# A change to a kernel

A Trainium2 kernel in raw Bass. Each change is traced through the code before it is run; then its result is given, and at the end why.

## The inputs

From the reference program:

~~~python
D_MODEL = 1024
BATCH = 1
SEQ = 512
DEPTH = 2
D_MIX = D_MODEL
SSD_HEADS = 8
SSD_HEAD_DIM = 64
SSD_WIDTH = SSD_HEADS * SSD_HEAD_DIM
SSD_GROUPS = 2
SSD_STATE = 128
SSD_CONV = 4
SSD_CHUNK = 128
SSD_CONV_DIM = SSD_WIDTH + 2 * SSD_GROUPS * SSD_STATE
MLA_HEADS = 4
MLA_Q_LORA = 256
MLA_KV_LORA = 128
MLA_NOPE = 64
MLA_ROPE = 32
MLA_V = 64
MLA_QK = MLA_NOPE + MLA_ROPE
MLA_WIDTH = MLA_HEADS * MLA_V
ROPE_BASE = 10000.0
MOBA_HEADS = 4
MOBA_HEAD_DIM = 64
MOBA_WIDTH = MOBA_HEADS * MOBA_HEAD_DIM
MOBA_BLOCK = 256
MOBA_TOPK = 3
Q_BLOCK = 128
REL_BUCKETS = 32
REL_MAX_DIST = 128
N_EXPERTS = 16
N_EXPERT_GROUPS = 4
EXPERTS_PER_GROUP = N_EXPERTS // N_EXPERT_GROUPS
TOPK_GROUPS = 1
TOPK_EXPERTS = 2
D_EXPERT = 512
EPS = 1e-6
IN_SIZES = (SSD_WIDTH, SSD_CONV_DIM, SSD_HEADS, MLA_Q_LORA, MLA_KV_LORA, MLA_ROPE, MOBA_WIDTH, MOBA_WIDTH, MOBA_WIDTH)
N_IN = sum(IN_SIZES)
kernel_name = "hybrid_ssd_mla_moba_moe_block"
~~~

The reference program's inputs, by name, type and shape:

~~~text
x: float32 [1, 512, 1024]
c: float32 [1, 1024]
ada_w: float32 [2, 1024, 6144]
ada_b: float32 [2, 6144]
norm_mix_g: float32 [2, 1024]
norm_ffn_g: float32 [2, 1024]
w_in: float32 [2, 1024, 2728]
ssd_conv_w: float32 [2, 4, 1024]
ssd_conv_b: float32 [2, 1024]
ssd_dt_bias: float32 [2, 8]
ssd_a_log: float32 [2, 8]
ssd_d: float32 [2, 8]
ssd_norm_g: float32 [2, 512]
mla_q_norm_g: float32 [2, 256]
mla_w_uq: float32 [2, 256, 384]
mla_kv_norm_g: float32 [2, 128]
mla_w_ukv: float32 [2, 128, 512]
mla_q_gain: float32 [2, 96]
mla_k_gain: float32 [2, 96]
mla_out_g: float32 [2, 256]
moba_q_gain: float32 [2, 64]
moba_k_gain: float32 [2, 64]
moba_out_g: float32 [2, 256]
rel_bias: float32 [32, 4]
w_out: float32 [2, 1024, 1024]
router_w: float32 [1024, 16]
router_bias: float32 [16]
moe_w_gate: float32 [2, 16, 1024, 512]
moe_w_up: float32 [2, 16, 1024, 512]
moe_w_down: float32 [2, 16, 512, 1024]
~~~

## The kernel

This version passes the check below. Parts that the changes do not touch are left out, as marked.

~~~python
from contextlib import ExitStack
import numpy as np
import concourse.bass as bass
from concourse import mybir
F32 = mybir.dt.float32
F32R = mybir.dt.float32r
I32 = mybir.dt.int32
ACT = mybir.ActivationFunctionType
ALU = mybir.AluOpType
AX = mybir.AxisListType
P = 128
S, D, DEPTH = 512, 1024, 2
T = S // P
KD = D // P
NH, HP, NST = 8, 64, 128
NIN = 2728
MH, DQ, DN, DR, DV = 4, 96, 64, 32, 64
NE, DE = 16, 512
NOV = 7
NTL = NE + 1
# ... lines 21 to 24 left out
Z0, DT0, CQ0, CKV0, KR0, MQ0, MK0, MV0, NPROJ = 0, 512, 520, 776, 904, 936, 1192, 1448, 1704
C_ID, C_TRI, C_NEG, C_STR, C_ONE, C_MASK = 0, 128, 256, 384, 512, 640
# ... lines 27 to 42 left out
    half = DR // 2
# ... lines 44 to 69 left out
class Counted:
    def __init__(self, eng, sem):
        self.eng, self.sem, self.n = eng, sem, 0
    def __call__(self, ins):
# ... lines 74 to 80 stand in the diff
        address[name] = -(-nc.sbuf_base // 32) * 32
        return ctx.enter_context(nc.sbuf_tensor(name, shape, dt))
    sems = []
    def sem(name):
        sems.append(ctx.enter_context(nc.semaphore(name)))
        return sems[-1]
    x = sb("x", [P, T, D])
    mod = sb("mod", [P, 6 * D])
    gain = sb("gain", [P, D])
    actT = sb("actT", [P, KD, S])
    cst = sb("cst", [P, C_N])
    biasm = sb("biasm", [P, MH, S])
    rw = sb("rw", [P, KD, NE])
    rbias = sb("rbias", [P, NE])
    csil = sb("csil", [P, KD])
    prow = sb("prow", [64, P])
    pcol = sb("pcol", [P, 64])
    hpar = sb("hpar", [P, 3, NH])
# ... lines 99 to 103 left out
    ring = sb("ring", [P, 3, 4096])
# ... lines 105 to 108 left out
    def view(off, *dims, of=work):
        n = int(np.prod(dims))
        v = of[:, off:off + n]
        if len(dims) == 2:
            return v.rearrange("p (a b) -> p a b", a=dims[0])
        if len(dims) == 3:
            return v.rearrange("p (a b c) -> p a b c", a=dims[0], b=dims[1])
        return v
    proj = view(0, T, NPROJ)
# ... lines 118 to 120 left out
    s0 = 10944
# ... lines 122 to 137 left out
    sq = view(s0 + 1536, 1536)
    rtmp = view(s0 + 3584, 4, 320)
# ... lines 140 to 145 stand in the diff
    cqT = actT[:, 0:3, :]
    qrow = actT[:, 3:6, :].rearrange("p a b -> p (a b)").rearrange("p (t n) -> p t n", t=T)
    slots = [ring[:, n, :] for n in range(3)] + [view(4096 * n, 4096) for n in range(3)]
# ... lines 149 to 162 left out
    IN_ORDER = (1, 2, 3, 0, 4, 5)
# ... lines 164 to 171 left out
    u, au, ex, y1, r1, dt, dta = (sv(8 + 32 * k, 32) for k in range(7))
    eac, tend, cd, lny = (sv(264 + 32 * k, 32) for k in range(4))
    cums = sv(740, 64)
    acs, tot = cums[:, 0:32], cums[:, 32:64]
    ealog = sv(392, 8)
    ss_c, rs_c = sv(400, 8), sv(408, 8)
# ... lines 178 to 199 left out
    ps = [ctx.enter_context(nc.psum_tensor(f"ps{n}", [P, 512], F32)) for n in range(8)]
# ... lines 201 to 206 left out
    ones = cst[:, C_ONE:C_ONE + P]
    epsc = cst[:, C_EPS:C_EPS + 1]
    par = sem("small_params_loaded")
    gain_ld = sem("gain_loaded")
    next_ld = [sem(f"next_ada_block{b}_loaded") for b in range(4)]
# ... lines 212 to 217 stand in the diff
    slot_ld = [sem(f"slot{n}_loaded") for n in range(6)]
    vch = sem("vector_step")
# ... lines 220 to 226 stand in the diff
    pcol_sb = sem("params_in_columns")
    xss = sem("x_squares_summed")
    g_used = sem("gain_used")
# ... lines 230 to 237 left out
    silu_dn = sem("conv_silu_done")
    sp_u = sem("dt_abs_done")
    sp_e = sem("dt_exp_done")
    sp_y = sem("dt_one_plus_exp_done")
    sp_l = sem("dt_log_done")
# ... lines 243 to 247 left out
    c_ss = sem("latent_squares_summed")
# ... lines 249 to 272 left out
    qkv_ps = sem("mla_qkv_in_psum")
# ... lines 274 to 307 left out
    xt_ev = sem("expert_tokens_columns_out")
# ... lines 309 to 311 left out
    gu_ps = sem("gate_up_in_psum")
    sil = sem("gate_silu_done")
    hid_dn = sem("hidden_done")
# ... lines 315 to 333 left out
# ... lines 334 to 340 stand in the diff
            if b == 3:
                sp.wait_ge(next_ps, 1)
            src = A["ada_w"][bass.ds(layer, 1), :, 512 * b:512 * b + 512].rearrange("l (k p) n -> p (l k) n", p=P)
            sp.dma_start(slots[where[b]].rearrange("p (k n) -> p k n", k=KD), src).then_inc(next_ld[b], 16)
    def first_ada_bias(sp, layer):
        sp.dma_start(mod[:, 0:2 * D], A["ada_b"][bass.ds(layer, 1), 0:2 * D].broadcast_to([P, 2 * D])).then_inc(next_b, 16)
    def first_ada_sums(pe, where, banks):
        for b, bank in enumerate(banks):
            pe.wait_ge(next_ld[b], 16)
            w = slots[where[b]].rearrange("p (k n) -> p k n", k=KD)
            for k in range(KD):
                mm = pe.matmul(ps[bank][:, :], csil[:, k:k + 1].to_broadcast([P, P]), w[:, k, :],
                               start=k == 0, stop=k == KD - 1)
            mm.then_inc(next_ps, 1)
    def first_ada_out(v, banks):
        v.wait_ge(next_b, 16)
        for b, bank in enumerate(banks):
            v.wait_ge(next_ps, b + 1)
            m_ = mod[:, 512 * b:512 * b + 512]
            v.tensor_tensor(m_, ps[bank][:, :], m_, ALU.add).then_inc(next_ev, 1)
    bias_rows = view(1024, MH, 640)
    with nc.Block() as block:
# ... lines 363 to 398 left out
        def _(a):
            a.wait_ge(acc_ps, 1)
            a.activation(csil[:], ps[5][:, 0:KD], ACT.Silu).then_inc(ach, 1)
            for h in range(MH):
                a.wait_ge(acc_ps, h + 2)
                a.activation(bias_rows[:, h, 0:512], ps[h][:, :], ACT.Copy).then_inc(ach, 1)
# ... lines 405 to 446 stand in the diff
        def at_layer(ap, names="a n"):
            return ap[bass.ds(L, 1)]
# ... lines 449 to 474 stand in the diff
                        (A["mla_q_norm_g"][bass.ds(L, 1)].rearrange("l (f p) -> (l f) p", p=P), 40, 2, P),
                        (A["mla_kv_norm_g"][bass.ds(L, 1)].rearrange("l (f p) -> (l f) p", p=P), 42, 1, P),
                        (A["ssd_norm_g"][bass.ds(L, 1)].rearrange("l (f p) -> (l f) p", p=P), 43, 4, P),
                        (A["mla_out_g"][bass.ds(L, 1)].rearrange("l (f p) -> (l f) p", p=P), 47, 2, P),
                        (A["moba_out_g"][bass.ds(L, 1)].rearrange("l (f p) -> (l f) p", p=P), 49, 2, P),
# ... lines 480 to 505 stand in the diff
                def load_expert(n, j, number):
                    w, k = ((w_gate, KD), (w_up, KD), (w_down, 4))[j]
# ... lines 508 to 521 stand in the diff
# ... lines 522 to 525 left out
                    for j in range(2):
                        sp.wait_ge(gu_ps, 2 * (e - 2) + 1 + j)
                        load_expert(3 * (e % 2) + j, j, number)
                    if e >= 3:
                        sp.wait_ge(y_ps, 2 * (e - 3) + 2)
# ... lines 531 to 544 stand in the diff
                        sp.wait_ge(turn, i + 1)
                        eid = sp.value_load(ctl[0:1, bass.ds(i + 2, 1)], min_val=0, max_val=NE - 1)
                        for j, (w, k) in enumerate(((w_gate, KD), (w_up, KD), (w_down, 4))):
# ... lines 548 to 575 stand in the diff
# ... lines 576 to 590 left out
                for i, b in enumerate(IN_ORDER):
                    wd = in_width[b]
                    w_parts = [in_part(b, half) for half in range(2)]
                    for t in range(T):
                        n = group_no[("in", b, t)]
                        bank_free(n)
                        for k in range(KD):
# ... lines 598 to 601 left out
                            for m, (w_, h_) in enumerate(((hi, hl), (lo, hh), (hi, hh))):
                                first_, last_ = k == 0 and m == 0, k == KD - 1 and m == 2
                                if b in (1, 2):
                                    mm = pe.matmul(ps[n % 2][:, :], w_[:, P * t:P * t + P], h_, start=first_, stop=last_)
# ... lines 606 to 623 stand in the diff
                for c in range(T):
# ... lines 625 to 638 left out
                    for g in range(2):
                        if c > 0:
                            pe.wait_ge(seg_dn, 2 * (c - 1) + g + 1)
                        for h in range(4):
                            col = 8 * c + 4 * g + h
                            pe.matmul(ps[4 + g][:, P * h:P * h + P], ident, negt, start=True, stop=False)
                            mm = pe.matmul(ps[4 + g][:, P * h:P * h + P], dta[:, col:col + 1].to_broadcast([P, P]), tri,
# ... lines 646 to 652 stand in the diff
# ... lines 653 to 658 left out
                    if c > 0:
                        pe.wait_ge(h_dn, c)
                        pe.wait_ge(y_dn, c)
                        for g in range(2):
                            mm = pe.matmul(ps[7][:, 256 * g:256 * g + 256], xbcT[:, 6 + g, cs],
                                           hst[:, 256 * g:256 * g + 256], start=True, stop=True)
# ... lines 665 to 677 stand in the diff
# ... lines 678 to 717 left out
                def pv(n):
# ... lines 719 to 722 left out
                    for k in range(t + 1):
                        v = kv[:, k, 128 * h + DN:128 * h + DN + DV] if h < MH else \
                            proj[:, k, MV0 + HP * (h - MH):MV0 + HP * (h - MH) + HP]
                        mm = pe.matmul(ps[6 + h % 2][:, DV * t:DV * t + DV], pT[:, n % 2, P * k:P * k + P], v,
# ... lines 727 to 736 stand in the diff
# ... lines 737 to 744 left out
# ... lines 745 to 751 stand in the diff
# ... lines 752 to 779 left out
# ... lines 780 to 786 stand in the diff
                        pe.matmul(ps[5][:, NE * t:NE * t + NE], stri if tt == t else ones,
# ... lines 788 to 796 left out
# ... lines 797 to 803 stand in the diff
# ... lines 804 to 850 left out
                with pe.Fori(0, NOV - 1) as i:
                    with pe.If(nov > i + 1):
# ... lines 853 to 871 left out
                        for b in range(2):
                            for k in range(4):
# ... lines 874 to 883 stand in the diff
                def x_squares(after_w_out):
                    for t in range(T):
                        if after_w_out:
                            a.wait_ge(wo_ev, 2 * t + 2)
# ... lines 888 to 911 left out
                a.activation(pcol[:], ps[2][:, 0:64], ACT.Copy).then_inc(pcol_sb, 1)
# ... lines 913 to 915 left out
# ... lines 916 to 921 stand in the diff
                        n = group_no[("in", b, t)]
                        a.wait_ge(acc_ps, n + 1)
# ... lines 924 to 930 left out
                        a.activation(dst, ps[n % 2][:, 0:in_width[b]], ACT.Silu if b == 0 else ACT.Copy
                                     ).then_inc(win_ev, 1)
# ... lines 933 to 954 stand in the diff
                a.activation(eac, acs, ACT.Exp).then_inc(cume, 1)
# ... lines 956 to 961 stand in the diff
# ... lines 962 to 964 left out
                    a.activation(xs[:, c % 2, :], ps[2][:, :], ACT.Copy).then_inc(xs_cp, 1)
# ... lines 966 to 969 left out
                    a.activation(bmcb[:, c % 2, :], ps[3][:, :], ACT.Copy).then_inc(bm_cp, 1)
# ... lines 971 to 976 stand in the diff
                                     accum_out=ss_y[:, 2 * c + g:2 * c + g + 1]).then_inc(ysq, 1)
                for t in range(T):
                    a.wait_ge(qkv_ps, 2 * t + 1)
                    a.activation(qrow[:, t, :], ps[4 + t % 2][:, 0:384], ACT.Copy).then_inc(qkv_ev, 1)
# ... lines 981 to 1082 left out
                with a.Fori(0, NOV - 1) as i:
                    with a.If(nov > i + 1):
# ... lines 1085 to 1091 left out
                        a.activation(hT, ps[4][:, :].rearrange("p (k n) -> p k n", k=4), ACT.Copy).then_inc(ov_he, 1)
            @block.vector
            def _(v):
# ... lines 1095 to 1105 stand in the diff
                        n = 2 * t + b
                        v.wait_ge(acc_ps, group_no[("out", b, t)] + 1)
# ... lines 1108 to 1120 left out
                def in_weights_lo(i):
                    for half in range(2):
                        raw, lo, hi = in_part(IN_ORDER[i], half)
                        v.wait_ge(in_w_hi, 2 * i + half + 1)
                        v.tensor_tensor(lo, raw, hi.bitcast(F32), ALU.subtract).then_inc(in_w_lo, 1)
                def h_rows(base, shift, scale):
# ... lines 1127 to 1133 stand in the diff
                        if base:
# ... lines 1135 to 1147 left out
                in_weights_lo(1)
# ... lines 1149 to 1155 stand in the diff
                    y_ = yt[:, f % 2, :]
                    step(v.tensor_scalar(y_, xbcT[:, f, 3:3 + S], pcol[:, 24 + f:25 + f], pcol[:, 32 + f:33 + f],
                                         ALU.mult, ALU.add))
                    for k in (2, 1, 0):
                        ins = v.scalar_tensor_tensor(y_, xbcT[:, f, k:k + S], pcol[:, 8 * k + f:8 * k + f + 1], y_,
                                                     ALU.mult, ALU.add)
                        if k:
# ... lines 1163 to 1199 stand in the diff
                                    ).then_inc(c_ev, 1)
# ... lines 1201 to 1256 left out
                for c in range(T):
# ... lines 1258 to 1264 stand in the diff
                    step(v.tensor_reduce(ss_h[:, col:col + 16], s_.rearrange("p (a n) -> p a n", a=16), AX.X, ALU.add))
                v.wait_ge(y_dn, 4)
# ... lines 1267 to 1279 stand in the diff
                sq4 = sq[:, 0:T * DR].rearrange("p (t n) -> p t n", t=T)
                step(v.tensor_tensor(sq4, kr, kr, ALU.mult))
# ... lines 1282 to 1288 stand in the diff
                    raw, lo, hi = out_part(b, half)
# ... lines 1290 to 1336 left out
                for n in range(8 * T):
# ... lines 1338 to 1344 left out
                        head_out(h - 1)
# ... lines 1346 to 1352 stand in the diff
                                     bc(rs_y[:, 8:12].unsqueeze(2), T, 256), ALU.mult))
                v.tensor_tensor(proj[:, :, MQ0:MQ0 + 256], proj[:, :, MQ0:MQ0 + 256],
                                bc(rs_y[:, 12:16].unsqueeze(2), T, 256), ALU.mult).then_inc(yn, 1)
                for j in range(KD):
                    v.wait_ge(yc_hi, j + 1)
                    v.scalar_tensor_tensor(yL[:, j, :], ps[2 + j % 4][:, :], pcol[:, 43 + j:44 + j],
# ... lines 1359 to 1364 stand in the diff
# ... lines 1365 to 1400 left out
# ... lines 1401 to 1407 stand in the diff
# ... lines 1408 to 1493 left out
                for t in range(T):
                    v.wait_ge(cg[t], 32)
                    step(v.scalar_tensor_tensor(x[:, t, :], chosen[:, 2 * t, :], w12[:, 0, t:t + 1], x[:, t, :],
# ... lines 1497 to 1504 stand in the diff
                def rstd(dst, src, width, done):
# ... lines 1506 to 1510 left out
                g.wait_ge(h_ps, 2 * T)
# ... lines 1512 to 1520 stand in the diff
                        g.wait_ge(y_dn, c)
                    else:
                        g.wait_ge(h_ps, 2 * T)
# ... lines 1524 to 1529 stand in the diff
# ... lines 1530 to 1603 left out
def kernel(**inputs):
# ... lines 1605 to 1607 left out
    arrays, aps = {}, {}
# ... lines 1609 to 1611 left out
        aps[name] = nc.dram_tensor(f"in_{name}", a.shape, mybir.dt.from_np(a.dtype), kind="ExternalInput").ap()
    cpack, bucket_oh = shape_constants()
    arrays["shape_constants"], arrays["bucket_one_hot"] = cpack, bucket_oh
    cp = nc.dram_tensor("shape_constants", cpack.shape, F32, kind="ExternalInput").ap()
    bo = nc.dram_tensor("bucket_one_hot", bucket_oh.shape, F32, kind="ExternalInput").ap()
    out = nc.dram_tensor("out", (1, S, D), F32, kind="ExternalOutput").ap()
# ... lines 1618 to 1623 stand in the diff
~~~

## The check

Each version is built for the chip and then run in the instruction-level simulator with its race detector on. The run must end, and the outputs must be finite and agree with the reference within bounds. A version can fail by a data race, a semaphore race, a deadlock, NaN or inf, wrong values, a read of memory that it has not written, or a refusal by the build. The simulator fills memory that was never written with NaN and refuses most reads of bytes that still belong to an earlier tile.

## Change 1, to the kernel above

~~~diff
--- before.py
+++ after.py
@@ -74,7 +74,7 @@
         ins.then_inc(self.sem, 1)
         self.n += 1
         self.eng.wait_ge(self.sem, self.n)
-def trunk(nc, A, out, cpack, bucket_oh, relv, hf_rows, y_rows):
+def trunk(nc, A, out, cpack, bucket_oh, relv, hf_rows, y_rows, mod_rows):
     ctx = ExitStack()
     address = {}
     def sb(name, shape, dt=F32):
@@ -140,6 +140,11 @@
     hrow = view(18432, 2, D)
     zeros = view(18688, 512)
     hfrow = view(12288, T, D)
+    ada_half = [ring[:, 0, 2048 * j:2048 * j + 2048].rearrange("p (k n) -> p k n", k=4) for j in range(2)]
+    ada_acc = [gain[:, 512 * j:512 * j + 512] for j in range(2)]
+    yt_sq = view(s0 + 6144, 512)
+    def ada_bias_row(m):
+        return biasm[32 * (m % 4):32 * (m % 4) + 1, m // 4, :]
     def h_row(base, t):
         return hfrow[:, t, :] if base else hrow[:, t % 2, :]
     ws = view(16384, 2, 512)
@@ -212,6 +217,12 @@
     next_b = sem("next_ada_bias_loaded")
     next_ps = sem("next_ada_in_psum")
     next_ev = sem("next_ada_block_out")
+    ada_ld = [sem(f"ada_half{j}_loaded") for j in range(2)]
+    ada_b_ld = sem("ada_bias_rows_loaded")
+    ada_sm = sem("ada_products_added")
+    ada_ps = sem("ada_row_in_psum")
+    ada_row = sem("ada_row_out")
+    row_st = sem("ada_rows_stored")
     modb_ld = sem("mod_bias_loaded")
     bias_ld = sem("attention_bias_loaded")
     zero_wr = sem("further_rows_zeroed")
@@ -220,7 +231,6 @@
     ach = sem("scalar_step")
     gch = sem("gpsimd_step")
     acc_ps = sem("acc_in_psum")
-    ada_ev = sem("ada_block_out")
     win_ev = sem("w_in_block_out")
     wo_ev = sem("w_out_block_out")
     pcol_ps = sem("params_transposed")
@@ -334,7 +344,7 @@
     cdn = sem("token_tile_combined")
     first, last = sems[0].num, sems[-1].num
     assert last - first == len(sems) - 1
-    ADA_AT_START, ADA_AT_END = (0, 1, 2, 0), (3, 0, 1, 3)
+    ADA_AT_START = (0, 1, 2, 0)
     FURTHER = (4, 5, 2)
     def first_ada(sp, layer, where, b0, b1):
         for b in range(b0, b1):
@@ -405,42 +415,40 @@
             a.activation(bias_rows[:, :, 512:640], ps[4][:, :].rearrange("p (h n) -> p h n", h=MH), ACT.Copy
                          ).then_inc(ach, 1)
     nc.all_engine_barrier(sems_to_clear=range(first, last + 1))
-    mixer_loads = [("in", b) for b in IN_ORDER] \
-        + [("ada", 4), ("ada", 5), ("mla", 0)] + [("ada", b) for b in range(6, 11)] \
-        + [("out", 0), ("out", 1), ("ada", 11)]
-    NML = len(mixer_loads)
-    last_load = [max(n for n in range(NML) if (n + 1) % 3 == j) for j in range(3)]
-    load_no = {what: n for n, what in enumerate(mixer_loads)}
+    RING = {("in", b): 1 + i % 2 for i, b in enumerate(IN_ORDER)}
+    RING.update({("mla", 0): 0, ("out", 0): 1, ("out", 1): 2})
+    NADA = 12
+    ADA_AFTER = {5: 0, 7: 1, 10: 2, 11: 3, 13: 4, 14: 5, 17: 6, 18: 7, 21: 8}
+    ADA_ADDS = KD + 1
+    def ada_added(m, half):
+        return ada_sm, ADA_ADDS * m + (KD // 2) * (half + 1)
+    def ada_total_ready(m):
+        return ada_sm, ADA_ADDS * (m + 1)
+    def ada_block(m, layer):
+        return (layer, 4 + m) if m < 8 else ((layer + 1) % DEPTH, m - 8)
     in_width = [min(512, NIN - 512 * b) for b in range(6)]
-    groups = [("in", b, t) for b in IN_ORDER for t in range(T)] \
-        + [("ada", b, 0) for b in range(4, 11)] + [("out", b, t) for t in range(T) for b in range(2)] \
-        + [("ada", 11, 0)]
+    groups = [("in", b, t) for b in IN_ORDER for t in range(T)] + [("out", b, t) for t in range(T) for b in range(2)]
     group_no = {g: n for n, g in enumerate(groups)}
-    def slot_read(n):
-        what, b = mixer_loads[n]
-        if what == "mla":
-            return qkv_ps, 2 * T
+    def read_by_pe(what, b):
         return acc_ps, 1 + max(m for m, g in enumerate(groups) if g[:2] == (what, b))
     w_in_read = max(m for m, g in enumerate(groups) if g[0] == "in") + 1
     def in_part(b, half):
-        n, wd, i = (load_no[("in", b)] + 1) % 3, in_width[b], IN_ORDER.index(b)
+        n, wd, i = RING["in", b], in_width[b], IN_ORDER.index(b)
         cols = slice(4 * wd * half, 4 * wd * (half + 1))
         return slots[n][:, cols], slots_r[n][:, cols], in_hi[2 * (i % 2) + half][:, 0:4 * wd]
     def out_part(b, half):
-        n, cols = (load_no[("out", b)] + 1) % 3, slice(2048 * half, 2048 * (half + 1))
+        n, cols = RING["out", b], slice(2048 * half, 2048 * (half + 1))
         return slots[n][:, cols], slots_r[n][:, cols], out_hi[2 * b + half]
     def out_loaded(b):
-        n = load_no[("out", b)]
-        return slot_ld[(n + 1) % 3], 16 * (n // 3 + 1) + (16 if n % 3 == load_no[("mla", 0)] % 3 else 0)
+        return slot_ld[RING["out", b]], 16 * (len(IN_ORDER) // 2 + 1)
     def in_loaded(b):
-        n = load_no[("in", b)]
-        return slot_ld[(n + 1) % 3], 16 * (n // 3 + 1)
+        return slot_ld[RING["in", b]], 16 * (IN_ORDER.index(b) // 2 + 1)
     def out_before(n, kind):
         return sum(1 for g in groups[:n] if g[0] == kind)
     DQK = [DQ] * MH + [HP] * MH
     o_col = [CQ0 + DV * h for h in range(MH)] + [MQ0 + HP * h for h in range(MH)]
     y_col = [0, 128, 256, 384, CQ0, CQ0 + 128, MQ0, MQ0 + 128]
-    base_ld = [16 * (last_load[j] // 3 + 2) + (16 if (load_no[("mla", 0)] + 1) % 3 == j else 0) for j in range(3)]
+    base_ld = [32 + 16, 64 + 16, 64 + 16]
     def expert_loaded(e, odd, j):
         return slot_ld[3 * odd + j], 8 * (e + 1) if odd else 8 * e + base_ld[j]
     with nc.Fori(0, DEPTH) as L:
@@ -449,26 +457,36 @@
         with nc.Block() as block:
             @block.sync
             def _(sp):
-                def load(what, b, n):
-                    slot = slots[(n + 1) % 3]
-                    if n >= 3:
-                        sp.wait_ge(*slot_read(n - 3))
-                    if what == "ada":
-                        src = A["ada_w"][bass.ds(L, 1), :, 512 * b:512 * b + 512].rearrange("l (k p) n -> p (l k) n", p=P)
-                        dst = slot.rearrange("p (k n) -> p k n", k=KD)
-                    elif what == "in":
-                        w = in_width[b]
+                def load(what, b):
+                    slot, loaded = slots[RING[what, b]], slot_ld[RING[what, b]]
+                    if what == "in":
+                        i, w = IN_ORDER.index(b), in_width[b]
+                        if i >= 2:
+                            sp.wait_ge(*read_by_pe("in", IN_ORDER[i - 2]))
                         src = A["w_in"][bass.ds(L, 1), :, 512 * b:512 * b + w].rearrange("l (k p) n -> p (l k) n", p=P)
                         dst = slot[:, 0:KD * w].rearrange("p (k n) -> p k n", k=KD)
                     elif what == "out":
+                        sp.wait_ge(*read_by_pe("in", IN_ORDER[4 + b]))
                         src = A["w_out"][bass.ds(L, 1), :, 512 * b:512 * b + 512].rearrange("l (k p) n -> p (l k) n", p=P)
                         dst = slot.rearrange("p (k n) -> p k n", k=KD)
                     else:
+                        sp.wait_ge(*ada_added(NADA - 1, 1))
                         src = A["mla_w_uq"][bass.ds(L, 1)].rearrange("l (k p) n -> p (l k) n", p=P)
-                        sp.dma_start(slot[:, 0:768].rearrange("p (k n) -> p k n", k=2), src).then_inc(slot_ld[(n + 1) % 3], 16)
+                        sp.dma_start(slot[:, 0:768].rearrange("p (k n) -> p k n", k=2), src).then_inc(loaded, 16)
                         src = A["mla_w_ukv"][bass.ds(L, 1)].rearrange("l p n -> p (l n)")
                         dst = slot[:, 768:1280]
-                    sp.dma_start(dst, src).then_inc(slot_ld[(n + 1) % 3], 16)
+                    sp.dma_start(dst, src).then_inc(loaded, 16)
+                def load_ada(m):
+                    layer, b = ada_block(m, L)
+                    for half in range(2):
+                        if m:
+                            sp.wait_ge(*ada_added(m - 1, half))
+                        src = A["ada_w"][bass.ds(layer, 1), 512 * half:512 * half + 512, 512 * b:512 * b + 512]
+                        sp.dma_start(ada_half[half], src.rearrange("l (k p) n -> p (l k) n", p=P)).then_inc(ada_ld[half], 16)
+                def load_ada_bias(j):
+                    layer, b = ada_block(4 * j, L)
+                    src = A["ada_b"][bass.ds(layer, 1), 512 * b:512 * b + 2048].rearrange("l (r n) -> (l r) n", r=4)
+                    sp.dma_start(biasm[0:P:32, j, :], src).then_inc(ada_b_ld, 16)
                 sp.wait_ge(pads, 1)
                 rows = [(A["ssd_conv_w"][bass.ds(L, 1)].rearrange("l k (f p) -> (l k f) p", p=P), 0, 32, P),
                         (A["ssd_conv_b"][bass.ds(L, 1)].rearrange("l (f p) -> (l f) p", p=P), 32, 8, P),
@@ -480,26 +498,39 @@
                         (A["mla_q_gain"][bass.ds(L, 1)], 51, 1, DQ), (A["mla_k_gain"][bass.ds(L, 1)], 52, 1, DQ),
                         (A["moba_q_gain"][bass.ds(L, 1)], 53, 1, HP), (A["moba_k_gain"][bass.ds(L, 1)], 54, 1, HP)]
                 sp.dma_start(gain[:], A["norm_mix_g"][bass.ds(L, 1)].broadcast_to([P, D])).then_inc(gain_ld, 16)
-                load(*mixer_loads[0], 0)
+                load("in", IN_ORDER[0])
                 for src, r0, nr, w in rows:
                     sp.dma_start(prow[r0:r0 + nr, 0:w], src).then_inc(par, 16)
                 for n, name in enumerate(("ssd_dt_bias", "ssd_a_log", "ssd_d")):
                     sp.dma_start(hpar[:, n, :], A[name][bass.ds(L, 1)].broadcast_to([P, NH])).then_inc(par, 16)
-                load(*mixer_loads[1], 1)
-                load(*mixer_loads[2], 2)
-                for n, (what, b) in enumerate(mixer_loads):
-                    if n == load_no[("mla", 0)]:
-                        sp.wait_ge(acc_ps, w_in_read)
-                        sp.dma_start(mod[:, 2 * D:], A["ada_b"][bass.ds(L, 1), 2 * D:].broadcast_to([P, 4 * D])
-                                     ).then_inc(modb_ld, 16)
-                        src = bass.AP(tensor=relv.tensor, offset=relv.offset + P - 1,
-                                      ap=[[MH * 640 - 1, P], [640, MH], [1, S]])
-                        sp.dma_start(biasm[:], src).then_inc(bias_ld, 16)
-                    if n >= 3:
-                        load(what, b, n)
-                    if n == load_no[("mla", 0)]:
-                        sp.wait_ge(g_used, 1)
-                        sp.dma_start(gain[:], A["norm_ffn_g"][bass.ds(L, 1)].broadcast_to([P, D])).then_inc(gain_ld, 16)
+                load("in", IN_ORDER[1])
+                for j in range(3):
+                    load_ada_bias(j)
+                load_ada(0)
+                load("in", IN_ORDER[2])
+                load_ada(1)
+                load_ada(2)
+                load("in", IN_ORDER[3])
+                for m in (3, 4, 5):
+                    load_ada(m)
+                load("in", IN_ORDER[4])
+                for m in (6, 7, 8):
+                    load_ada(m)
+                load("in", IN_ORDER[5])
+                for m in (9, 10, 11):
+                    load_ada(m)
+                load("mla", 0)
+                load("out", 0)
+                load("out", 1)
+                sp.wait_ge(acc_ps, w_in_read)
+                sp.wait_ge(row_st, 32)
+                sp.dma_start(mod[:, 2 * D:], mod_rows[bass.ds(L, 1), 2 * D:].broadcast_to([P, 4 * D])).then_inc(modb_ld, 16)
+                sp.wait_ge(ada_ps, NADA)
+                sp.dma_start(gain[:], A["norm_ffn_g"][bass.ds(L, 1)].broadcast_to([P, D])).then_inc(gain_ld, 16)
+                sp.wait_ge(row_st, 48)
+                src = bass.AP(tensor=relv.tensor, offset=relv.offset + P - 1,
+                              ap=[[MH * 640 - 1, P], [640, MH], [1, S]])
+                sp.dma_start(biasm[:], src).then_inc(bias_ld, 16)
                 w_gate = A["moe_w_gate"].rearrange("l e (k p) n -> (l e) p k n", p=P)
                 w_up = A["moe_w_up"].rearrange("l e (k p) n -> (l e) p k n", p=P)
                 w_down = A["moe_w_down"].rearrange("l e (k p) n -> (l e) p k n", p=P)
@@ -508,14 +539,15 @@
                     sp.dma_start(slots[n].rearrange("p (k n) -> p k n", k=k),
                                  w[bass.ds(L * NE + number, 1)].rearrange("o p k n -> p (o k) n")
                                  ).then_inc(slot_ld[n], 16)
-                for j in range(2):
-                    sp.wait_ge(*slot_read(last_load[j]))
-                    load_expert(j, j, 0)
+                sp.wait_ge(qkv_ps, 2 * T)
+                load_expert(0, 0, 0)
+                sp.wait_ge(*read_by_pe("out", 0))
+                load_expert(1, 1, 0)
                 sp.wait_ge(wo_ev, 8)
                 sp.wait_ge(xss, 2 * T)
                 for j in range(3):
                     load_expert(3 + j, j, 1)
-                sp.wait_ge(*slot_read(last_load[2]))
+                sp.wait_ge(*read_by_pe("out", 1))
                 load_expert(2, 2, 0)
                 for e in range(2, NTL):
                     if e == NE:
@@ -531,14 +563,8 @@
                         load_expert(3 * ((e - 1) % 2) + 2, 2, e - 1)
                 sp.wait_ge(y_ps, 2 * (NTL - 3) + 2)
                 load_expert(2, 2, number)
-                with sp.If(L < DEPTH - 1):
-                    sp.wait_ge(gu_ps, 2 * (NTL - 2) + 1)
-                    first_ada(sp, (L + 1) % DEPTH, ADA_AT_END, 0, 1)
-                    sp.wait_ge(gu_ps, 2 * (NTL - 1) + 1)
-                    first_ada(sp, (L + 1) % DEPTH, ADA_AT_END, 1, 2)
-                    sp.wait_ge(gu_ps, 2 * NTL)
-                    first_ada(sp, (L + 1) % DEPTH, ADA_AT_END, 2, 3)
-                    first_ada_bias(sp, (L + 1) % DEPTH)
+                sp.wait_ge(gu_ps, 2 * NTL)
+                sp.dma_start(mod[:, 0:2 * D], mod_rows[bass.ds(L + 1, 1), 0:2 * D].broadcast_to([P, 2 * D])).then_inc(next_b, 16)
                 nov = sp.value_load(ctl[0:1, 0:1], min_val=0, max_val=NOV)
                 with sp.Fori(0, NOV - 1) as i:
                     with sp.If(nov > i + 1):
@@ -548,28 +574,18 @@
                             sp.dma_start(slots[FURTHER[j]].rearrange("p (k n) -> p k n", k=k),
                                          w[bass.ds(L * NE + eid, 1)].rearrange("o p k n -> p (o k) n")
                                          ).then_inc(ov_w, 16)
-                with sp.If(L < DEPTH - 1):
-                    first_ada(sp, (L + 1) % DEPTH, ADA_AT_END, 3, 4)
+                sp.wait_ge(next_b, 16)
             @block.tensor
             def _(pe):
-                def slot_of(what, b):
-                    n = load_no[(what, b)]
-                    extra = 16 if n % 3 == load_no[("mla", 0)] % 3 and n >= load_no[("mla", 0)] else 0
-                    pe.wait_ge(slot_ld[(n + 1) % 3], 16 * (n // 3 + 1) + extra)
-                    return slots[(n + 1) % 3]
                 def bank_free(n):
                     if n >= 2:
                         kind = groups[n - 2][0]
-                        pe.wait_ge({"ada": ada_ev, "in": win_ev, "out": wo_ev}[kind], out_before(n - 1, kind))
-                def ada(b):
-                    n = group_no[("ada", b, 0)]
-                    w = slot_of("ada", b).rearrange("p (k n) -> p k n", k=KD)
-                    bank_free(n)
-                    for k in range(KD):
-                        mm = pe.matmul(ps[n % 2][:, :], csil[:, k:k + 1].to_broadcast([P, P]), w[:, k, :],
-                                       start=k == 0, stop=k == KD - 1)
-                        if k == KD - 1:
-                            mm.then_inc(acc_ps, 1)
+                        pe.wait_ge({"in": win_ev, "out": wo_ev}[kind], out_before(n - 1, kind))
+                def ada_total(m):
+                    pe.wait_ge(*ada_total_ready(m))
+                    if m >= 2:
+                        pe.wait_ge(ada_row, m - 1)
+                    pe.matmul(ps[6 + m % 2][:, :], ones, ada_acc[m % 2], start=True, stop=True).then_inc(ada_ps, 1)
                 def to_columns(base, behind=None):
                     for t in range(T):
                         pe.wait_ge(hrow_dn, base + t + 1)
@@ -606,18 +622,20 @@
                                 else:
                                     mm = pe.matmul(ps[n % 2][:, 0:wd], h_[:, P * t:P * t + P], w_, start=first_, stop=last_)
                         mm.then_inc(acc_ps, 1)
-                ada(4)
-                ada(5)
+                        if n in ADA_AFTER:
+                            ada_total(ADA_AFTER[n])
                 pe.wait_ge(pcol_sb, 1)
                 pe.wait_ge(dta_dn, 1)
                 pe.matmul(ps[2][:, 0:32], tri, dta, start=True, stop=True)
                 pe.matmul(ps[2][:, 32:64], ones, dta, start=True, stop=True).then_inc(cum_ps, 1)
+                ada_total(9)
                 pe.wait_ge(c_nm, 1)
                 for j in range(3):
                     for t in range(T):
                         tr = pe.transpose(ps[3 + j][:, P * t:P * t + P],
                                           proj[:, t, CQ0 + P * j:CQ0 + P * j + P], ident)
                     tr.then_inc(c_ps, 1)
+                ada_total(10)
                 pe.wait_ge(cume, 3)
                 pe.wait_ge(c_ev, 3)
                 pe.wait_ge(silu_dn, 8)
@@ -646,7 +664,8 @@
                                            start=False, stop=True)
                         mm.then_inc(dec_ps, 1)
                     if c == 0:
-                        pe.wait_ge(ada_ev, 2)
+                        ada_total(11)
+                        pe.wait_ge(win_ev, 24)
                     if c < T - 1:
                         pe.wait_ge(bm_cp, c + 1)
                         pe.wait_ge(xde_dn, c + 1)
@@ -665,13 +684,16 @@
                         mm.then_inc(yo_ps, 1)
                     pe.wait_ge(m_dn, 2 * c + 2)
                     pe.wait_ge(xde_dn, c + 1)
+                    if c == 0:
+                        pe.wait_ge(ada_row, NADA)
                     for g in range(2):
                         for h in range(4):
                             hh = 4 * g + h
                             mm = pe.matmul(ps[6][:, HP * hh:HP * hh + HP], mt[:, g, P * h:P * h + P],
                                            xdt[:, c % 2, HP * hh:HP * hh + HP], start=True, stop=True)
                     mm.then_inc(yd_ps, 1)
-                w = slot_of("mla", 0)
+                pe.wait_ge(slot_ld[RING["mla", 0]], 32)
+                w = slots[RING["mla", 0]]
                 wq = w[:, 0:768].rearrange("p (k n) -> p k n", k=2)
                 wkv = w[:, 768:1280]
                 pe.wait_ge(y_dn, 4)
@@ -727,10 +749,7 @@
                                        start=k == 0, stop=k == t)
                     mm.then_inc(pv_ps, 1)
                 pe.wait_ge(h_dn, 3)
-                for b in range(6, 10):
-                    ada(b)
                 pe.wait_ge(qkv_ev, 2 * T)
-                pe.wait_ge(ada_ev, 6)
                 turn_qk(0)
                 scores(0)
                 scores(1)
@@ -745,7 +764,6 @@
                 pv(8 * T - 1)
                 pe.wait_ge(q_sb, 8)
                 pe.wait_ge(k_sb, 8)
-                ada(10)
                 pe.wait_ge(yn, 1)
                 for j in range(KD):
                     if j >= 4:
@@ -780,7 +798,6 @@
                 for t in range(T):
                     tr = pe.transpose(ps[5][:, NE * t:NE * t + NE], rt_cols[:, P * t:P * t + P], cst[0:NE, C_ID:C_ID + NE])
                 tr.then_inc(rt_rows, 1)
-                ada(11)
                 pe.wait_ge(both_dn, 1)
                 for t in range(T):
                     for tt in range(t + 1):
@@ -797,7 +814,6 @@
                 for m in range(2 * T):
                     mm = pe.matmul(ps[3][:, 0:NT], row_oh[:, m, :], tile_tok[:, m, :], start=m == 0, stop=m == 2 * T - 1)
                 mm.then_inc(tab_ps, 1)
-                pe.wait_ge(ada_ev, 8)
                 pe.wait_ge(pos_dn, 2)
                 def turn_x(e, odd):
                     pe.wait_ge(gat[odd], 8 * (e + 1) if odd else 8 * (e + 2))
@@ -874,10 +890,6 @@
                                 mm = pe.matmul(ps[6 + b][:, :], hT[:, k, :], w[:, k, 512 * b:512 * b + 512],
                                                start=k == 0, stop=k == 3)
                         mm.then_inc(ov_yp, 1)
-                with pe.If(L < DEPTH - 1):
-                    pe.wait_ge(hid_dn, NTL)
-                    pe.wait_ge(xt_ev, 2 * NTL)
-                    first_ada_sums(pe, ADA_AT_END, (5, 0, 1, 2))
             @block.scalar
             def _(a):
                 step = Counted(a, ach)
@@ -916,6 +928,25 @@
                 def conv_silu(f):
                     a.wait_ge(conv_dn, f + 1)
                     a.activation(xbcT[:, f, 3:3 + S], yt[:, f % 2, :], ACT.Silu).then_inc(silu_dn, 1)
+                def ada_row_out(m):
+                    a.wait_ge(ada_ps, m + 1)
+                    p0 = 32 * (m % 4)
+                    a.activation(ada_bias_row(m), ps[6 + m % 2][p0:p0 + 1, :], ACT.Copy).then_inc(ada_row, 1)
+                def dt_exp():
+                    a.wait_ge(sp_u, 1)
+                    a.activation(ex, au, ACT.Exp, scale=-1.0).then_inc(sp_e, 1)
+                    a.wait_ge(par, 14 * 16)
+                    a.activation(ealog, hpar[:, 1, :], ACT.Exp).then_inc(sp_e, 1)
+                def latent_squares():
+                    a.wait_ge(win_ev, 12)
+                    a.wait_ge(silu_dn, 8)
+                    for t in range(T):
+                        if t:
+                            a.wait_ge(c_ss, 2 * t)
+                        a.activation(yt_sq[:, 0:256], proj[:, t, CQ0:CQ0 + 256], ACT.Square, accum_out=ss_c[:, t:t + 1]
+                                     ).then_inc(c_ss, 1)
+                        a.activation(yt_sq[:, 256:384], proj[:, t, CKV0:CKV0 + 128], ACT.Square,
+                                     accum_out=ss_c[:, 4 + t:5 + t]).then_inc(c_ss, 1)
                 m = 0
                 for i, b in enumerate(IN_ORDER):
                     for t in range(T):
@@ -933,22 +964,16 @@
                         if 1 <= m <= 8:
                             conv_silu(m - 1)
                         m += 1
+                        if n in ADA_AFTER:
+                            ada_row_out(ADA_AFTER[n])
+                        if n == 15:
+                            dt_exp()
+                            latent_squares()
+                        if n == 18:
+                            a.wait_ge(sp_y, 1)
+                            a.activation(lny, y1, ACT.Ln).then_inc(sp_l, 1)
                     if i + 2 < len(IN_ORDER):
                         in_weights_hi(i + 2)
-                a.wait_ge(sp_u, 1)
-                a.activation(ex, au, ACT.Exp, scale=-1.0).then_inc(sp_e, 1)
-                a.wait_ge(par, 14 * 16)
-                a.activation(ealog, hpar[:, 1, :], ACT.Exp).then_inc(sp_e, 1)
-                a.wait_ge(sp_y, 1)
-                a.activation(lny, y1, ACT.Ln).then_inc(sp_l, 1)
-                a.wait_ge(win_ev, 24)
-                for t in range(T):
-                    if t:
-                        a.wait_ge(c_ss, 2 * t)
-                    a.activation(sq[:, 0:256], proj[:, t, CQ0:CQ0 + 256], ACT.Square, accum_out=ss_c[:, t:t + 1]
-                                 ).then_inc(c_ss, 1)
-                    a.activation(sq[:, 256:384], proj[:, t, CKV0:CKV0 + 128], ACT.Square, accum_out=ss_c[:, 4 + t:5 + t]
-                                 ).then_inc(c_ss, 1)
                 a.wait_ge(cum_ps, 1)
                 a.activation(cums, ps[2][:, 0:64], ACT.Copy).then_inc(cum_sb, 1)
                 a.wait_ge(cum_sb, 1)
@@ -956,6 +981,8 @@
                 a.activation(cd, tot, ACT.Exp).then_inc(cume, 1)
                 a.wait_ge(tend_d, 1)
                 a.activation(tend, tend, ACT.Exp).then_inc(cume, 1)
+                ada_row_out(9)
+                ada_row_out(10)
                 a.wait_ge(c_ss, 2 * T)
                 for c in range(T):
                     a.wait_ge(xs_ps, c + 1)
@@ -971,6 +998,8 @@
                     for g in range(2):
                         a.wait_ge(seg_dn, 2 * c + g + 1)
                         a.activation(seg[:, g, :], seg[:, g, :], ACT.Exp).then_inc(seg_ex, 1)
+                    if c == 0:
+                        ada_row_out(11)
                     a.wait_ge(y_dn, c + 1)
                     for g in range(2):
                         a.activation(xde[:, c % 2, 256 * g:256 * g + 256], proj[:, c, 256 * g:256 * g + 256], ACT.Square,
@@ -1095,11 +1124,23 @@
                 step = Counted(v, vch)
                 def bc(ap, *shape):
                     return ap.to_broadcast([P, *shape])
-                def ada_out(b):
-                    n = group_no[("ada", b, 0)]
-                    v.wait_ge(acc_ps, n + 1)
-                    m_ = mod[:, 512 * b:512 * b + 512]
-                    v.tensor_tensor(m_, ps[n % 2][:, :], m_, ALU.add).then_inc(ada_ev, 1)
+                add = Counted(v, ada_sm)
+                def ada_sum(m):
+                    acc, p0 = ada_acc[m % 2], 32 * (m % 4)
+                    if m >= 2:
+                        v.wait_ge(ada_ps, m - 1)
+                    for k in range(KD):
+                        if k % 4 == 0:
+                            v.wait_ge(ada_ld[k // 4], 16 * (m + 1))
+                        w = ada_half[k // 4][:, k % 4, :]
+                        if k:
+                            add(v.scalar_tensor_tensor(acc, w, csil[:, k:k + 1], acc, ALU.mult, ALU.add))
+                        else:
+                            add(v.tensor_scalar(acc, w, csil[:, 0:1], None, ALU.mult))
+                    if m == 0:
+                        v.wait_ge(ada_b_ld, 48)
+                    v.tensor_tensor(acc[p0:p0 + 1, :], acc[p0:p0 + 1, :], ada_bias_row(m), ALU.add).then_inc(ada_sm, 1)
+                    add.n += 1
                 v.memset(prow[:], 0.0).then_inc(pads, 1)
                 def w_out_add(t):
                     for b in range(2 if t < T else 0):
@@ -1127,7 +1168,7 @@
                     g_ = mod[:, D * scale:D * scale + D]
                     v.wait_ge(gain_ld, 16 + (16 if base else 0))
                     if base:
-                        v.wait_ge(ada_ev, 7)
+                        v.wait_ge(modb_ld, 16)
                     v.scalar_tensor_tensor(g_, g_, 1.0, gain[:], ALU.add, ALU.mult).then_inc(g_used, 1)
                     v.wait_ge(g_used, 2 if base else 1)
                     for t in range(T):
@@ -1149,7 +1190,7 @@
                 v.wait_ge(pcol_sb, 1)
                 v.memset(xbcT[:, :, 0:3], 0.0).then_inc(pads, 1)
                 v.wait_ge(pads, 2)
-                for f in range(8):
+                def conv(f):
                     v.wait_ge(win_ev, f + 1)
                     if f >= 2:
                         v.wait_ge(silu_dn, f - 1)
@@ -1163,37 +1204,54 @@
                             step(ins)
                         else:
                             ins.then_inc(conv_dn, 1)
-                    if f % 4 == 3:
-                        in_weights_lo(2 + f // 4)
+                conv(0)
+                conv(1)
+                ada_sum(0)
+                conv(2)
+                conv(3)
+                conv(4)
+                ada_sum(1)
+                in_weights_lo(2)
+                conv(5)
+                conv(6)
+                conv(7)
+                ada_sum(2)
+                ada_sum(3)
+                in_weights_lo(3)
+                ada_sum(4)
+                ada_sum(5)
                 in_weights_lo(4)
-                in_weights_lo(5)
                 v.wait_ge(par, 14 * 16)
                 v.wait_ge(win_ev, 12)
                 u3 = u.rearrange("p (t h) -> p t h", t=T)
                 step(v.tensor_tensor(u3, proj[:, :, DT0:DT0 + NH], bc(hpar[:, 0:1, :], T, NH), ALU.add))
                 v.scalar_tensor_tensor(au, u, -1.0, u, ALU.mult, ALU.max).then_inc(sp_u, 1)
+                ada_sum(6)
+                ada_sum(7)
                 v.wait_ge(sp_e, 1)
                 v.tensor_scalar(y1, ex, 1.0, None, ALU.add).then_inc(sp_y, 1)
                 v.wait_ge(sp_y, 1)
                 step(v.scalar_tensor_tensor(r1, y1, -1.0, ex, ALU.add, ALU.subtract))
                 step(v.reciprocal(tend, y1))
                 step(v.tensor_tensor(r1, r1, tend, ALU.mult))
+                in_weights_lo(5)
+                ada_sum(8)
                 v.wait_ge(sp_l, 1)
                 step(v.tensor_tensor(lny, lny, r1, ALU.subtract))
                 step(v.scalar_tensor_tensor(dt, u, 0.0, lny, ALU.max, ALU.add))
                 v.wait_ge(sp_e, 2)
                 v.scalar_tensor_tensor(dta.rearrange("p (t h) -> p t h", t=T), dt.rearrange("p (t h) -> p t h", t=T),
                                        -1.0, bc(ealog.unsqueeze(1), T, NH), ALU.mult, ALU.mult).then_inc(dta_dn, 1)
-                v.wait_ge(modb_ld, 16)
-                ada_out(4)
-                ada_out(5)
                 v.wait_ge(crs, 2)
                 step(v.tensor_tensor(proj[:, :, CQ0:CQ0 + 256], proj[:, :, CQ0:CQ0 + 256],
                                      bc(rs_c[:, 0:4].unsqueeze(2), T, 256), ALU.mult))
                 v.tensor_tensor(proj[:, :, CKV0:CKV0 + 128], proj[:, :, CKV0:CKV0 + 128],
                                 bc(rs_c[:, 4:8].unsqueeze(2), T, 128), ALU.mult).then_inc(c_nm, 1)
+                ada_sum(9)
+                ada_sum(10)
                 v.wait_ge(cum_sb, 1)
                 v.tensor_tensor(tend, tot, acs, ALU.subtract).then_inc(tend_d, 1)
+                ada_sum(11)
                 for j in range(3):
                     v.wait_ge(c_ps, j + 1)
                     v.tensor_scalar(cqT[:, j, :], ps[3 + j][:, :], pcol[:, 40 + j:41 + j], None, ALU.mult
@@ -1258,7 +1316,6 @@
                     for g in range(2):
                         y_ = proj[:, c, 256 * g:256 * g + 256]
                         step(v.tensor_scalar(y_, y_, rs_y[:, 2 * c + g:2 * c + g + 1], None, ALU.mult))
-                ada_out(6)
                 def squares(src, width, col):
                     s_ = sq[:, 0:T * width]
                     step(v.tensor_tensor(s_.rearrange("p (t n) -> p t n", t=T), src, src, ALU.mult))
@@ -1267,13 +1324,11 @@
                 v.wait_ge(ysq, 8)
                 squares(proj[:, :, MQ0:MQ0 + 256], 256, 32)
                 squares(proj[:, :, MK0:MK0 + 256], 256, 48)
-                ada_out(7)
                 v.wait_ge(qkv_ev, 2 * T)
                 kno = kv.rearrange("p t (h n) -> p t h n", h=MH)[:, :, :, 0:DN]
                 sq3 = sq[:, 0:T * 256].rearrange("p (t h n) -> p t h n", t=T, h=MH)
                 step(v.tensor_tensor(sq3, kno, kno, ALU.mult))
                 step(v.tensor_reduce(ss_h[:, 16:32], sq[:, 0:T * 256].rearrange("p (a n) -> p a n", a=16), AX.X, ALU.add))
-                ada_out(8)
                 v.wait_ge(kr_dn, 1)
                 squares(qrow, 384, 0)
                 kr = proj[:, :, KR0:KR0 + DR]
@@ -1282,7 +1337,6 @@
                 step(v.tensor_reduce(ss_kr, sq4, AX.X, ALU.add))
                 ssk = ss_h[:, 16:32].rearrange("p (t h) -> p t h", t=T)
                 v.tensor_tensor(ssk, ssk, bc(ss_kr.unsqueeze(2), T, MH), ALU.add).then_inc(hss, 1)
-                ada_out(9)
                 v.wait_ge(hrs, 1)
                 def out_weights_lo(b, half):
                     v.wait_ge(out_w_hi, 2 * b + half + 1)
@@ -1346,7 +1400,6 @@
                     if n in (26, 30):
                         out_weights_lo(0, (n - 26) // 4)
                 head_out(7)
-                ada_out(10)
                 v.wait_ge(yrs, 2)
                 v.wait_ge(o_dn, 8)
                 step(v.tensor_tensor(proj[:, :, CQ0:CQ0 + 256], proj[:, :, CQ0:CQ0 + 256],
@@ -1359,6 +1412,7 @@
                                            actT_r[:, j, :].bitcast(F32), ALU.mult, ALU.subtract).then_inc(yc_ev, 1)
                 out_weights_lo(1, 0)
                 out_weights_lo(1, 1)
+                v.wait_ge(modb_ld, 16)
                 w_out_add(0)
                 h_rows(T, 3, 4)
                 def weights_lo(e, odd, parts):
@@ -1401,7 +1455,6 @@
                 step(v.scalar_tensor_tensor(mb, oh1, 100 * NEG, mb, ALU.mult, ALU.add))
                 first_max(oh2, mb, NE, C_REV16, eqw)
                 v.tensor_tensor(both, oh1, oh2, ALU.add).then_inc(both_dn, 1)
-                ada_out(11)
                 def of_choice(dst, src):
                     step(v.tensor_tensor(oh_v, oh12, bc(src.unsqueeze(1), 2, T * NE), ALU.mult))
                     return v.tensor_reduce(dst.rearrange("p a t -> p (a t)"),
@@ -1497,8 +1550,6 @@
                                                 ALU.mult, ALU.add))
                     v.scalar_tensor_tensor(x[:, t, :], chosen[:, 2 * t + 1, :], w12[:, 1, t:t + 1], x[:, t, :],
                                            ALU.mult, ALU.add).then_inc(cdn, 1)
-                with v.If(L < DEPTH - 1):
-                    first_ada_out(v, (5, 0, 1, 2))
             @block.gpsimd
             def _(g):
                 step = Counted(g, gch)
@@ -1512,9 +1563,16 @@
                 step(g.memset(zeros, 0.0))
                 y3_ = y_rows.rearrange("(p n) d -> p n d", n=NT)[:, NE:NT, :].rearrange("p n (b m) -> p (n b) m", b=2)
                 g.dma_start(y3_, zeros.unsqueeze(1).to_broadcast([P, 2 * (NT - NE), 512])).then_inc(zero_wr, 16)
+                def store_ada_rows(j):
+                    layer, b = (L, 4 + 4 * j) if j < 2 else (L + 1, 0)
+                    g.wait_ge(ada_row, 4 * (j + 1))
+                    dst = mod_rows[bass.ds(layer, 1), 512 * b:512 * b + 2048].rearrange("l (r n) -> (l r) n", r=4)
+                    g.dma_start(dst, biasm[0:P:32, j, :]).then_inc(row_st, 16)
+                store_ada_rows(0)
                 g.wait_ge(c_ss, 2 * T)
                 rstd(rs_c[:, 0:4], ss_c[:, 0:4], 256, crs)
                 rstd(rs_c[:, 4:8], ss_c[:, 4:8], 128, crs)
+                store_ada_rows(1)
                 for c in range(T):
                     g.wait_ge(xs_cp, c + 1)
                     if c > 0:
@@ -1524,6 +1582,7 @@
                         g.wait_ge(par, 14 * 16)
                     g.tensor_tensor(xd.rearrange("p (h n) -> p h n", h=NH), xs[:, c % 2, :].rearrange("p (h n) -> p h n", h=NH),
                                     hpar[:, 2, :].unsqueeze(2).to_broadcast([P, NH, HP]), ALU.mult).then_inc(xd_dn, 1)
+                store_ada_rows(2)
                 g.wait_ge(ysq, 8)
                 rstd(rs_y[:, 0:8], ss_y[:, 0:8], 256, yrs)
                 cos = cst[:, C_COS:C_COS + 64].rearrange("p (t n) -> p t n", t=T)
@@ -1618,6 +1677,7 @@
     relv = nc.dram_tensor("bias_by_distance", (P, MH, 640), F32, kind="Internal").ap()
     hf_rows = nc.dram_tensor("ffn_rows", (S, D), F32, kind="Internal").ap()
     y_rows = nc.dram_tensor("expert_rows", (P * NT, D), F32, kind="Internal").ap()
-    trunk(nc, aps, out, cp, bo, relv, hf_rows, y_rows)
+    mod_rows = nc.dram_tensor("modulation_rows", (DEPTH + 1, 6 * D), F32, kind="Internal").ap()
+    trunk(nc, aps, out, cp, bo, relv, hf_rows, y_rows, mod_rows)
     r = _run(nc, [arrays], core_ids=[0])
     return r.results[0]["out"]
~~~

### Trace

**Step 1. The hunks.**
- `trunk` gains `mod_rows`, DRAM of (3, 6144).
- New views: `ada_half` (ring slot 0), `ada_acc` (`gain`), `yt_sq` (work), `ada_bias_row` (`biasm`, partitions 0/32/64/96).
- New semaphores `ada_ld[2]`, `ada_b_ld`, `ada_sm`, `ada_ps`, `ada_row`, `row_st`; `ada_ev` goes.
- The load list becomes `RING`: slots 1 and 2 for w_in and w_out, slot 0 for ada and then mla. `groups` loses ada; `base_ld` is restated.
- SP: new load order, mod loaded from `mod_rows`, and the end-of-layer ada sums replaced by a load of `mod[:, 0:2*D]`.
- PE: `ada_total(m)` into ps[6 + m%2]; waits change at c == 0 and before mla.
- Scalar: `ada_row_out`, with `dt_exp` and `latent_squares` moved inside the w_in loop.
- Vector: `ada_sum(m)` spread out, `ada_out` removed, `modb_ld` waited later.
- GpSimd: `store_ada_rows(0..2)`, each raising `row_st` by 16.

**Step 2. Arithmetic of a block.** For k = 0..7 the accumulator gains `w*csil[:, k]`, with rows 128*k + p, which is csil's column order. The bias goes to one partition p0 only, and the ones matmul sums 128 partitions, so every output row is the dot product plus the bias once. Row p0 is copied out. Both SBUF inputs of the bias add start at p0, the same quadrant. The values are right.

**Step 3. Counts on `ada_sm`.** Each block gives 8 counted adds plus one bias add, and `add.n += 1` covers the last. Block 0 ends at 9 and block 11 at 108. `ada_added(m, 0)` is 9m+4 and `ada_added(m, 1)` is 9m+8. Load m of a half waits for block m-1's last read of that half, so `ada_ld[half] >= 16*(m+1)` never has two loads of one half in flight.

**Step 4. Accumulator and banks.** Block m reuses its `gain` half after `ada_ps >= m-1`, meaning total m-2 has finished. Total m reuses its bank after `ada_row >= m-1`, meaning row m-2 is out. At c == 0 the ps[6] products wait for `ada_row` 12, and the printed ps[7] products start at c = 1. The state product formerly behind `ada_ev` 2 now has `win_ev` 24, the release of ps[0] and ps[1]. Its own lines are left out.

**Step 5. Does the early phase deadlock?**
- n = 5: total 0 needs `ada_sum(0)`, after conv(1), `win_ev` 2.
- n = 7: total 1 needs `ada_sum(1)` after conv(4), `win_ev` 5 and `silu_dn` 3; its load stands behind in[2], which needs `acc_ps` 4. All are reached.
- n = 10 and 11: `ada_sum(2)` follows conv(7), which needs `win_ev` 8 and `silu_dn` 6; `ada_sum(3)` needs `ada_ps` 2.
- Group 12 needs `in_weights_lo(3)`, after `ada_sum(3)`, and in[3]'s load needs `acc_ps` 8.
- The in[4] load stands behind `load_ada(5)`, which needs `ada_sum(4)`, which needs `ada_ps` 3 from n = 10.
- Scalar at n = 15 runs `dt_exp`; `sp_u` comes before `ada_sum(6)`. In[5]'s load needs `ada_sum(7)`, which needs `ada_ps` 6 from n = 14.
- Scalar at n = 18 waits `sp_y`, given after `ada_sum(7)`; `ada_sum(8)` needs `ada_ps` 7 from n = 17.

No cycle appears through n = 23.

**Step 6. Blocks 9 to 11.** `ada_sum(9)` follows `crs` 2, which needs `c_ss` 8 (scalar at n = 15) and GpSimd past `ada_row` 4. Total 9 needs `ada_row` 8. `ada_sum(10)` needs `ada_ps` 9, total 8. `ada_sum(11)` needs `ada_ps` 10, total 9. Total 11 needs `ada_row` 10, given after `tend_d`. Row 11 is copied before scalar waits `y_dn`, so PE's wait for `ada_row` 12 ends.

**Step 7. Slot counts.** Slot 0 receives two mla transfers (32) and the expert makes 48. Slots 1 and 2 receive three w_in loads and one w_out, so 64, and 80 with the expert. `base_ld` agrees. Expert 0's slot 0 waits `qkv_ps` 8, the last mla read.

**Step 8. Reused SBUF.** The norm_ffn gain load waits `ada_ps` 12. Attention bias into `biasm` waits `row_st` 48, all three stores. `latent_squares` writes `yt_sq` after `silu_dn` 8 and reads columns complete at `win_ev` 12. The work layout is left out.

**Step 9. Which increments can meet `row_st >= 32`?** GpSimd issues three DMAs, each `.then_inc(row_st, 16)`, behind `ada_row` 4, 8 and 12. SP does `sp.wait_ge(row_st, 32)` and then reads `mod_rows[L, 2*D:]`, written by stores 0 and 1. Is store 2 held until the wait has been met, or until store 1 has landed? GpSimd never waits on `row_st`. After store 1 it runs the c loop and issues store 2 with no completion wait for store 1. The loop's waits hang on scalar, vector and PE progress (`xs_cp`, `y_dn`, `h_ps`) and on SP's parameter loads (`par`). What SP issues first after the wait is mod, gain and attention bias; vector first waits `modb_ld` in the printed lines before `w_out_add(0)`, far after the chunks. So nothing orders store 2 behind SP's wait.

**Step 10. Is that harmless because the queue is one?** No. The Trainium skill's DMA page says a transfer's 16 increments come from engines that finish independently, and that with two DMAs in flight on one semaphore an earlier threshold can be reached by the later one's increments. Store 0's 16, part of store 1's and part of store 2's can add to 32 while rows of store 1 are missing. A shared queue does not order completion. The time gap makes this unlikely in values, but no edge excludes it. Other intermediate waits, on `gain_ld`, `ada_ld` and `slot_ld`, have their next load behind a consumer of the previous one; this one does not. `ada_b_ld` 48 waits for its whole total and is safe.

**Step 11. End of layer.** `mod_rows[L+1, 0:2048]` comes from store 2, and SP passed `row_st` 48 earlier. Row 2 exists for L = 1. SP waits `next_b` 16 before the block ends.

**Step 12. Weighing.** Arithmetic, slot counts and the traced waits close. The open fault is the `row_st` wait for 32, which store 2's increments can help to meet. It exists in both layers and does not need an unlucky value to be seen by a race detector. A memory race on `mod_rows` is the same fault's consequence. The forecast is a semaphore race; a pass remains possible if completions on GpSimd's queue are modelled as ordered.

Verdict before the run: it fails with a semaphore race (chance of passing: 36 in 100).

### Result

The version failed with a semaphore race.

~~~text
SemaphoreRace: Pool (I-6067) increments semaphore 115:ada_rows_stored from 32 to 48 and is not ordered after SP (I-470)'s wait for it >= 32, which can be met by Pool (I-6033) (incremented it to 16), Pool (I-6046) (incremented it to 32) and also by Pool (I-6046) (incremented it to 32) and this update: on hardware the wait may pass after either.
~~~

## Trying a fix

Steps 9 and 10 found it: I-6033, I-6046 and I-6067 are stores 0, 1 and 2 on `row_st`, and I-470 is SP's wait for 32. Store 2 must come after that wait or the 32 it counts; GpSimd can wait for 32 itself, leaving every total unchanged.

~~~diff
--- before.py
+++ after.py
@@ -1567,4 +1567,6 @@
                     layer, b = (L, 4 + 4 * j) if j < 2 else (L + 1, 0)
                     g.wait_ge(ada_row, 4 * (j + 1))
+                    if j == 2:
+                        g.wait_ge(row_st, 32)
                     dst = mod_rows[bass.ds(layer, 1), 512 * b:512 * b + 2048].rearrange("l (r n) -> (l r) n", r=4)
                     g.dma_start(dst, biasm[0:P:32, j, :]).then_inc(row_st, 16)
~~~

GpSimd issues store 2 only once stores 0 and 1 have completed, so its 16 are ordered after the increments SP counts. The final 48 is unchanged. The new wait needs only two DMAs already issued, so it adds no cycle. What remains is a second fault hidden behind this stop, most likely in the left-out work layout that `yt_sq` shares, or in wrong values. The traced counts close, so a pass is more likely than not. Chance of passing: 73 in 100.

The patched version passed the check.

The pass confirms the added wait in the simulator; it was not run on a chip. The patch cures the fault: store 2 is issued only after both counted stores have completed. It gives up the overlap of store 2 with those stores, and GpSimd's later work stands behind the wait too. A semaphore of its own for store 2 would also do, if SP's wait for `row_st` 48 became a wait for that semaphore beside the wait for 32. The forecast's `yt_sq` risk was a guess at left-out lines; no such fault showed.

## Why change 1 failed

A wait for part of a semaphore's total is safe when each later increment is ordered after the wait, or after the increments that the wait counted. Store 2 had neither. The Trainium skill's DMA page supplies the ground: each engine posts its own +1 when its data has landed.

Before the change `mod[:, 2 * D:]` took its bias by one load of `ada_b`, and the sums reached it through PSUM behind `acc_ps`, so these rows were not stored to DRAM and read back, and there was no `row_st` to share.

On a chip, 16 from store 0 plus parts of stores 1 and 2 can make 32 while rows of store 1 are missing, and `mod` would take stale rows. The time between the stores makes that rare; not run.

The trace in hindsight. The forecast before the run was right. Step 9 decided it by asking which increments can meet 32 and finding no wait on `row_st` in GpSimd; step 10 supplied the arithmetic of partial completions. Both hold.

The recounts hold: 9 increments of `ada_sm` per block and 108 at the end, and slot counts 32 + 16 and 64 + 16.

Steps 4 and 8 rested partly on left-out lines (the state product, the work layout). The patched version's pass settles, for the simulator, the doubts over the early waits, banks 6 and 7, `yt_sq` and the end of the layer. Whether the checker would also report a memory race on `mod_rows` stays open, since no message shows one.

To carry over. When a change makes several DMAs count on one semaphore and a consumer waits for a partial total, check that the next DMA is issued only after that wait has been met, or after the DMAs that it counts have completed. Issue from one queue does not give that order.
